# A change to a kernel

A Trainium2 kernel in Tile. Each change is traced through the code before it is run; then its result is given, and at the end why.

## The inputs

From the reference program:

~~~python
D_MODEL = 1024
BATCH = 1
SEQ = 512
DEPTH = 1
GRID_W = 64
HEAD_DIM = 64
N_Q_HEADS = 8
N_KV_HEADS = 2
Q_PER_KV = N_Q_HEADS // N_KV_HEADS
ATTN_WIDTH = N_Q_HEADS * HEAD_DIM
KV_WIDTH = N_KV_HEADS * HEAD_DIM
Q_BLOCK = 128
ROPE_THETA = 10000.0
AXIAL_DIM = HEAD_DIM // 2
SSD_D_INNER = D_MODEL
SSD_HEADDIM = 64
SSD_HEADS = SSD_D_INNER // SSD_HEADDIM
SSD_GROUPS = 2
SSD_HEADS_PER_GROUP = SSD_HEADS // SSD_GROUPS
SSD_STATE = 128
CONV_K = 5
CHUNK = 128
CONV_CH = SSD_D_INNER + 2 * SSD_GROUPS * SSD_STATE
N_BRANCH = 2
D_FF = ((8 * D_MODEL // 3 + 255) // 256) * 256
EPS = 1e-6
IN_SPLITS = (ATTN_WIDTH, KV_WIDTH, KV_WIDTH, SSD_D_INNER, CONV_CH, 2 * SSD_HEADS, N_BRANCH * D_MODEL)
D_IN_PROJ = sum(IN_SPLITS)
kernel_name = "hybrid_gqa_ssd_gated_sandwich_block"
_drawn_inputs = setup_inputs
def setup_inputs(seed: int = 0) -> dict:
    key = jax.random.key(seed)
    ks = jax.random.split(key, 24)
    L = DEPTH
    nrm = lambda k, shape, fan_in: jax.random.normal(k, shape, jnp.float32) * fan_in ** -0.5
    gain = lambda k, shape: 1.0 + 0.05 * jax.random.normal(k, shape, jnp.float32)
    dt0 = jnp.exp(jax.random.uniform(ks[6], (2, L, SSD_HEADS), jnp.float32, math.log(1e-3), math.log(1e-1)))
    dt_bias = dt0 + jnp.log(-jnp.expm1(-dt0))
    a_log = jnp.log(jax.random.uniform(ks[7], (2, L, SSD_HEADS), jnp.float32, 1.0, 16.0))
    return {
        "x": jax.random.normal(ks[0], (BATCH, SEQ, D_MODEL), jnp.float32),
        "w_in": nrm(ks[1], (L, D_MODEL, D_IN_PROJ), D_MODEL),
        "q_norm": gain(ks[2], (L, HEAD_DIM)),
        "k_norm": gain(ks[3], (L, HEAD_DIM)),
        "conv_w": nrm(ks[4], (L, CONV_K, CONV_CH), CONV_K),
        "conv_b": 0.02 * jax.random.normal(ks[5], (L, CONV_CH), jnp.float32),
        "dt_bias_f": dt_bias[0],
        "dt_bias_b": dt_bias[1],
        "a_log_f": a_log[0],
        "a_log_b": a_log[1],
        "d_skip": 1.0 + 0.1 * jax.random.normal(ks[8], (L, SSD_HEADS), jnp.float32),
        "ssd_norm": gain(ks[9], (L, SSD_D_INNER)),
        "w_attn_proj": nrm(ks[10], (L, ATTN_WIDTH, D_MODEL), ATTN_WIDTH),
        "w_ssd_proj": nrm(ks[11], (L, SSD_D_INNER, D_MODEL), SSD_D_INNER),
        "w_out": nrm(ks[12], (L, D_MODEL, D_MODEL), D_MODEL),
        "norm1_pre": gain(ks[13], (L, D_MODEL)),
        "norm1_post": gain(ks[14], (L, D_MODEL)),
        "norm2_pre": gain(ks[15], (L, D_MODEL)),
        "norm2_post": gain(ks[16], (L, D_MODEL)),
        "w_gate_up": nrm(ks[17], (L, D_MODEL, 2 * D_FF), D_MODEL),
        "w_down": nrm(ks[18], (L, D_FF, D_MODEL), D_FF),
    }
def setup_inputs(seed=0):
    import zlib
    import numpy as np
    out = dict(_drawn_inputs(seed))
    spreads = {}
    factors = {'q_norm': 8.0, 'k_norm': 8.0, 'conv_b': 2.845}
    for name, (base, spread) in spreads.items():
        noise = np.random.default_rng([zlib.crc32(name.encode()), seed]).standard_normal(out[name].shape)
        drawn = base * np.exp(spread * noise) if base else spread * noise
        out[name] = __import__('jax').numpy.asarray(drawn.astype(out[name].dtype))
    for name, factor in factors.items():
        out[name] = (out[name] * factor).astype(out[name].dtype)
    return out
~~~

## The kernel

This version passes the check below. Parts that the changes do not touch are left out, as marked.

~~~python
import numpy as np
from contextlib import ExitStack
from itertools import chain
import concourse.bass as bass
import concourse.tile as tile
from concourse import mybir
F32 = mybir.dt.float32
F32R = mybir.dt.float32r
BF16 = mybir.dt.bfloat16
I32 = mybir.dt.int32
U32 = mybir.dt.uint32
AF = mybir.ActivationFunctionType
ALU = mybir.AluOpType
AX = mybir.AxisListType
PSUM = bass.MemoryType.PSUM
DRAM = bass.MemoryType.DRAM
P = 128
D = 1024
S = 512
NT = S // P
KD = D // P
HD = 64
NQ = 8
NKV = 2
DFF = 2816
NF = DFF // P
EPS = 1e-6
NG = 2
XBH = 4
KVH = (0, 1, 3)
RBK = (5, 2)
RK = 5
XAT = (0, 0, 2, 4, 6, 8, 8, 8, 8)
WARM = 9
AHEAD = 2
C_TRIF, C_TRIB, C_ID, C_DEL, C_END = 0, 128, 256, 384, 392
R_DTB, R_AL, R_D, R_QK, R_END = 0, 32, 64, 80, 336
PAIRS = 8
NPLAIN = 3
class Halves:
    def __init__(self, tiles):
        self.tiles = tiles
    def __getitem__(self, at):
        p, c = at
        i = c.start // 512
        return self.tiles[i][p, c.start - 512 * i : c.stop - 512 * i]
class Block:
    def __init__(self, ctx, tc, a, out):
        self.tc, self.nc, self.a, self.out = tc, tc.nc, a, out
        self.V, self.A, self.G, self.T = tc.nc.vector, tc.nc.scalar, tc.nc.gpsimd, tc.nc.tensor
        pool = lambda name, bufs, **kw: ctx.enter_context(tc.tile_pool(name=name, bufs=bufs, **kw))
        self.cp = pool("cp", 1)
        self.tp = pool("tp", 6)
        self.wp = pool("wp", 3)
        self.mp = pool("mp", 1)
        self.ap = None
        self.early = ExitStack()
        self.bp = self.early.enter_context(tc.tile_pool(name="bp", bufs=4))
        self.sp = self.early.enter_context(tc.tile_pool(name="sp", bufs=1))
        self.pp = pool("pp", 2, space=PSUM)
        self.dp = pool("dp", 1, space=DRAM)
        self.n = 0
        self.wseq, self.wraw, self.wready = self.weights(), [], []
    def nm(self, s):
        self.n += 1
        return f"{s}_{self.n}"
    SLOTS = {"x": 14, "z": 8, "q": 15, "t": 17, "e": 17, "a": 4}
    def slot(self, tag, shape, dt=F32, name="s"):
        pool = {"t": self.mp, "a": self.ap}.get(tag, self.sp)
        return pool.tile([P] + list(shape), dt, tag=tag, name=self.nm(name), bufs=self.SLOTS[tag])
    def const(self, shape, dt=F32, name="c"):
        n = self.nm(name)
        return self.cp.tile(list(shape), dt, tag=n, name=n)
    def tiny(self, n, name="t", dt=F32):
        return self.tp.tile([P, 16], dt, tag=name, name=self.nm(name))[:, :n]
    def ps(self, tag):
        return self.pp.tile([P, 512], F32, tag=tag, name=self.nm(tag))
    def load(self, dst, src):
        self.nc.sync.dma_start(dst, src)
    def weights(self):
        a = self.a
        for k0, kn in ((0, 3), (3, 3), (6, 2)):
            yield a["w_kv"][:, k0 : k0 + kn, :], kn * 288, "d" if k0 == 6 else "v"
        for j in range(12):
            yield a["w_xbc"][j], 1024, "g" if j < 3 else "d"
        for n in range(2):
            for i in range(4):
                yield a["w_z"][n, i], 1024, "gv"[n]
        for j in range(2 * KD):
            yield a["w_g"][j], 1024, "v" if j < 2 else "d"
        for j in range(KD):
            yield a["w_ap"][j], 512, "g"
        for j in range(KD):
            yield a["w_sp"][j], 1024, "g"
        for j in range(KD):
            yield a["w_o"][j], 1024, "gggggvvv"[j]
    def wload(self):
        c = next(self.wseq, None)
        if c is not None:
            src, n, lo = c
            raw = self.wp.tile([P, 1024], F32, tag="raw", name=self.nm("raw"))
            self.load(raw[:, :n], src)
            self.wraw.append((raw, n, lo, src))
    def wnext(self, ahead=AHEAD):
        while len(self.wready) <= ahead and self.presplit():
            pass
        return self.wready.pop(0)
    def presplit(self):
        if not self.wraw:
            self.wload()
        if not self.wraw:
            return False
        raw, n, lo, src = self.wraw.pop(0)
        e = self.V if lo == "v" else self.G
        h, l = (self.wp.tile([P, 1024], F32R, tag=s, name=self.nm(s), bufs=4) for s in ("whi", "wlo"))
        self.A.copy(h[:, :n], raw[:, :n])
        if lo == "d":
            self.A.mul(l[:, :n], raw[:, :n], -1.0)
            self.G.dma_start(l[:, :n], src, accum_op=ALU.add)
        else:
            e.tensor_tensor(l[:, :n], raw[:, :n], h[:, :n].bitcast(F32), ALU.subtract)
        self.wready.append((h, l))
        return True
    def square_sum(self, dst, src, scale=1.0):
        j = self.tp.tile([P, 512], BF16, tag="junk", name=self.nm("junk"), bufs=1)
        self.A.activation(j, src, AF.Square, scale=scale, accum_out=dst)
    def row_rstd(self, ss, dst, sqrt=False):
        V = self.V
        s2 = ss.rearrange("p (t i) -> p t i", i=2)
        v = self.tiny(NT, "rv")
        V.tensor_tensor(v, s2[:, :, 0], s2[:, :, 1], ALU.add)
        V.tensor_scalar(v, v, 1.0 / D, EPS, ALU.mult, ALU.add)
        V.tensor_copy(dst, self.rsqrt(v, NT, sqrt))
        diag = self.slot("t", [NT, P], name="diag")
        V.tensor_tensor(diag, self.ident.unsqueeze(1).to_broadcast([P, NT, P]), dst.unsqueeze(2).to_broadcast([P, NT, P]), ALU.mult)
        return diag.rearrange("p t s -> p (t s)")
    def spread(self, diag, bank, tag):
        p = self.ps(bank)
        self.T.matmul(p, self.ones, diag, start=True, stop=True)
        row = self.slot(tag, [S], name="row")
        self.A.copy(row, p)
        return row
    def mm3(self, o, lh, ll, rh, rl, first, last):
        self.T.matmul(o, ll, rh, start=first, stop=False)
        self.T.matmul(o, lh, rl, start=False, stop=False)
        self.last_mm = self.T.matmul(o, lh, rh, start=False, stop=last)
    def hilo(self, hi, lo, src):
        self.last_hi = self.A.copy(hi, src)
        self.last_lo = self.V.tensor_tensor(lo, src, hi.bitcast(F32), ALU.subtract)
    def rsqrt(self, v, n, sqrt=False):
        V = self.V
        nv, y, t = (self.tiny(n, s) for s in ("rn", "ry", "rt"))
        V.tensor_scalar(nv, v, -0.5, None, ALU.mult)
        if sqrt:
            self.last_sqrt = self.A.activation(t, v, AF.Sqrt)
            V.reciprocal(y, t)
        return self.newton(v, nv, y, t, 1 if sqrt else 3)
    def newton(self, v, nv, y, t, steps):
        V = self.V
# ... lines 160 to 163 left out
        for _ in range(steps):
            if v.shape[-1] == 1:
                V.tensor_scalar(t, y, y, nv, ALU.mult, ALU.mult)
            else:
                V.tensor_tensor(t, y, y, ALU.mult)
                V.tensor_tensor(t, t, nv, ALU.mult)
            V.scalar_tensor_tensor(y, t, 1.5, y, ALU.add, ALU.mult)
        return y
    def rms_cols(self, halves, sqrt=False, scale=1.0):
        V, A = self.V, self.A
        ss = self.tiny(2, "ss")
        for i, h in enumerate(halves):
            self.square_sum(ss[:, i : i + 1], h, scale)
            if i == 0:
                V.tensor_scalar(ss[:, 0:1], ss[:, 0:1], 1.0 / D, EPS, ALU.mult, ALU.add)
        v = self.tiny(1, "rv")
        V.tensor_scalar(v, ss[:, 1:2], 1.0 / D, ss[:, 0:1], ALU.mult, ALU.add)
        return self.rsqrt(v, 1, sqrt)
    def gain(self, name, tag):
        g = []
        for i in range(2):
            t = self.slot(tag, [512], name="gn")
            self.load(t, self.a[name][i * 512 : i * 512 + 512].partition_broadcast(P))
            g.append(t)
        return g
    def setup(self):
# ... lines 190 to 193 left out
        raws = [self.wp.tile([P, 1024], F32, tag="raw", name=self.nm("raw")) for _ in range(3)]
        raws.append(Halves([self.slot("q", [512], name="raw") for _ in range(2)]))
        wh, wl = ([self.wp.tile([P, 1024], F32R, tag=n, name=self.nm(n), bufs=4) for _ in range(4)] for n in ("whi", "wlo"))
# ... lines 197 to 200 left out
        for k in range(KD):
            xT.append(self.slot("t", [S], name="xT"))
            self.load(xT[k], a["xT"][k * P : k * P + P])
            if k == 0:
                self.load(gcol, a["norm1_pre"])
            self.load(half(raws, k), a["w_q"][k // 2, :, k % 2 * 512 : k % 2 * 512 + 512])
            if k == 4:
                self.load(self.ident, a["cst"][:, C_ID : C_ID + P])
            for t, i in xs[XAT[k] : XAT[k + 1]]:
                self.load(x[t][i], a["x"][t * P : t * P + P, i * 512 : i * 512 + 512])
        for _ in range(3):
            self.wload()
# ... lines 213 to 216 left out
        with self.tc.manual_schedule(engines=engines):
# ... lines 218 to 223 left out
            for k in range(KD):
# ... lines 225 to 228 left out
                V.scalar_tensor_tensor(xl[k], xT[k], gcol[:, k : k + 1], xh[k].bitcast(F32), ALU.mult, ALU.subtract)
                last = (V if k < 1 else G).tensor_tensor(half(wl, k), half(raws, k), half(wh, k).bitcast(F32), ALU.subtract)
                for t, i in xs[XAT[k] : XAT[k + 1]]:
                    self.square_sum(ss[:, 2 * t + i : 2 * t + i + 1], x[t][i])
# ... lines 233 to 235 left out
            for k in range(KD):
                for t in range(NT):
                    tok = slice(t * P, t * P + P)
                    self.mm3(pq[t], xh[k][:, tok], xl[k][:, tok], half(wh, k), half(wl, k), k == 0, k == KD - 1)
                    if (k, t) == RBK:
                        T.matmul(rb, self.ones, diag, start=True, stop=True)
        self.hT = [[self.bp.tile([P, 4, S], F32R, tag="b8", name=self.nm("hT")) for _ in range(2)] for _ in range(2)]
# ... lines 243 to 254 left out
        with self.tc.issue_after(self.last_hi.ins):
            for t in range(NT):
                A.mul(q[t], pq[t], self.rstd[:, t : t + 1])
        self.load(cst[:, 0:C_ID], a["cst"][:, 0:C_ID])
        self.load(cst[:, C_DEL:C_END], a["cst"][:, C_DEL:C_END])
        self.identr = self.const([P, P], F32R, "identr")
        with self.tc.issue_after(last.ins):
            G.tensor_copy(self.identr, self.ident)
        self.rows = self.const([P, R_END], name="rows")
        self.load(self.rows, a["rows"].partition_broadcast(P))
        self.gssd = self.const([P, KD], name="gssd")
        self.load(self.gssd, a["ssd_norm"])
        self.cw = self.const([P, 12, 6], name="cw")
        self.load(self.cw, a["conv"])
        hr = self.slot("t", [4, 40], name="hr")
        self.hr = [hr[:, i] for i in range(4)]
# ... lines 271 to 273 left out
    def hk(self, T2, k, sl=slice(0, S)):
        return T2[0][k // 4][:, k % 4, sl], T2[1][k // 4][:, k % 4, sl]
    def rope_tables(self):
        V = self.V
        tab = self.slot("t", [2, NT, HD], name="tab")
        self.load(tab, self.a["rope"])
        cos, sin = tab[:, 0], tab[:, 1]
        gq = self.rows[:, R_QK : R_QK + 256].rearrange("p (i d) -> p i d", i=4)
# ... lines 282 to 288 left out
    def head_squares(self, src, i):
        sq = self.slot("t", [512], name="sq")
        self.A.activation(sq, src, AF.Square)
        self.V.tensor_reduce(self.hr[0][:, 8 * i : 8 * i + 8], self.hv(sq), AX.X, ALU.add)
    def head_rstd(self):
        ss, nv, y, t = self.hr
        self.V.tensor_scalar(ss, ss, 1.0 / HD, EPS, ALU.mult, ALU.add)
        self.V.tensor_scalar(nv, ss, -0.5, None, ALU.mult)
        self.newton(ss, nv, y, t, 3)
        self.hr = y
    def head_rope(self, src, cos, sin, nh):
        n = nh * HD
        h3 = lambda z: z.rearrange("p (h d) -> p h d", h=nh)
        v5 = lambda z: z.rearrange("p (h e b d) -> p h e b d", h=nh, e=2, b=2)
        b1, b2 = self.slot("t", [n], name="b1"), self.slot("t", [n], name="b2")
        for b in range(2):
            self.G.tensor_tensor(v5(b2)[:, :, :, b], v5(src)[:, :, :, 1 - b], sin(b), ALU.mult)
        self.V.tensor_tensor(h3(b1), h3(src), cos, ALU.mult)
        return b1, b2
    def head_norm(self, b1, b2, nh, r, e):
        h = b1.rearrange("p (h d) -> p h d", h=nh)
        self.V.tensor_tensor(b1, b1, b2, ALU.add)
        e.tensor_tensor(h, h, r.unsqueeze(2).to_broadcast([P, nh, HD]), ALU.mult)
        return h
    def trr(self, dst, src):
        self.T.transpose(dst.bitcast(F32R), src, self.identr)
    def qrope(self, q, t):
        tab = self.rs[:, 0, t].rearrange("p (e b d) -> p e b d", e=2, b=2)
        bb = self.head_rope(q, self.rc[:, 0, t].unsqueeze(1).to_broadcast([P, NQ, HD]),
                            lambda b: tab[:, :, b].unsqueeze(1).to_broadcast([P, NQ, 2, 16]), NQ)
        yield
        r = self.head_norm(*bb, NQ, self.hr[:, 8 * t : 8 * t + 8], self.G)
        yield
        for i in range(2):
            st = self.slot("t", [4, 2, HD], F32R, "stq")
            self.hilo(st[:, :, 0], st[:, :, 1], r[:, 4 * i : 4 * i + 4])
            self.stq[t].append(st)
        yield
    def q_transposed(self, h):
        p = self.ps("sb")
        for t in range(NT):
            self.trr(p[:, t * P : t * P + P], self.stq[t][h // 4][:, h % 4].rearrange("p e d -> p (e d)"))
        qT = self.slot("q", [S], F32R, "qT")
        (self.A.copy if h % 2 else self.V.tensor_copy)(qT, p)
        self.qT.append(qT)
    def kvproj(self):
# ... lines 335 to 341 left out
        self.vt = self.cp.tile([P, NT, NKV * HD], F32, tag="vt", name=self.nm("vt"))
# ... lines 343 to 345 left out
        for k in range(KD):
            for t, pk in enumerate(pks):
                hh, hl = self.hk(self.hT, k, slice(t * P, t * P + P))
                self.mm3(pk[:, :288], hh, hl, *w[k], k == 0, k == KD - 1)
        for t, pk in enumerate(pks):
            A.copy(kk[:, t], pk[:, :128])
# ... lines 352 to 354 left out
    def krope(self, kk):
        V, A = self.V, self.A
# ... lines 357 to 372 left out
    def k_transposed(self, half):
        for e in range(2):
            p = self.ps("sb")
            for i in range(4):
                self.trr(p[:, i * P : i * P + P], self.stk[half][e][:, i].rearrange("p e d -> p (e d)"))
            p4 = p.rearrange("p (t g s) -> p t g s", t=2, g=2)
            for g in range(NKV):
                dst = self.kT[g][e][:, half * 256 : half * 256 + 256].rearrange("p (t s) -> p t s", t=2)
                self.A.copy(dst, p4[:, :, g])
    def decays(self):
        V, A, T = self.V, self.A, self.T
        new = lambda name: self.const([P, NT, 32], name=name)
        packs = []
        def tmp(name):
            i = len(packs) % 4
            if i == 0:
                packs.append(self.slot("t", [4, NT, 32], name="dk"))
            else:
                packs.append(packs[-1])
            return packs[-1][:, i]
# ... lines 393 to 406 left out
        V.tensor_tensor(ln, ln, m, ALU.add)
        self.dt = dt = new("dt")
        V.scalar_tensor_tensor(dt, x, 0.0, ln, ALU.max, ALU.add)
        ea = self.rows[:, R_AL : R_AL + 32]
# ... lines 411 to 429 left out
        V.tensor_copy(f2(tot), p[:, 128:256])
        self.ecs, self.dec, self.wst = new("ecs"), new("dec"), new("wst")
        A.activation(self.ecs, fg, AF.Exp)
        A.activation(self.dec, tot, AF.Exp)
# ... lines 434 to 445 left out
        self.lT, self.rT = (self.cp.tile([P, NT, P], F32R, tag=n, name=self.nm(n)) for n in ("lT", "rT"))
# ... lines 447 to 453 left out
    def xbc(self, qs, kk, z):
# ... lines 455 to 458 left out
        def heads():
            self.head_squares(kk.rearrange("p t d -> p (t d)"), NT)
            self.head_rstd()
# ... lines 462 to 473 left out
        def silu():
            self.last_silu = A.activation(u[-1], u[-1], AF.Silu)
            if len(u) > 8:
                (self.BT if len(u) < 11 else self.CT).append(u[-1])
        engines = {getattr(mybir.EngineType, n) for n in ("PE", "Activation", "DVE", "Pool")}
        with self.tc.manual_schedule(engines=engines):
            for j in range(12):
# ... lines 481 to 487 left out
                for f in second:
                    f()
                un = self.slot("z" if j < 8 else "x", [S], name="u")
                A.activation(un, p, AF.Identity, bias=self.cw[:, j, 5:6], scale=self.cw[:, j, 2:3])
                if u:
# ... lines 493 to 506 left out
    def x_transposed(self, half, u, c):
        p = self.ps("sa")
        for i in range(4):
            self.T.transpose(p[:, i * P : i * P + P], u[4 * half + i][:, c * P : c * P + P], self.ident)
        self.A.copy(self.xs[c][half], p)
    def b_transposed(self, u):
        p = self.ps("sa")
        for c in range(NT):
            self.T.transpose(p[:, c * P : c * P + P], u[:, c * P : c * P + P], self.ident)
        b = self.slot("x", [NT, P], name="Bt")
        self.A.copy(b, p.rearrange("p (c n) -> p c n", c=NT))
        self.Bt.append(b)
    def chan_major(self, p, wh, wl, hT, sl=slice(0, S), ks=range(KD), first=True, last=True):
        ks = list(ks)
        for k in ks:
            hh, hl = self.hk(hT, k, sl)
            c = slice(k * P, k * P + P)
            self.mm3(p[:, sl], wh[:, c], wl[:, c], hh, hl, first and k == ks[0], last and k == ks[-1])
    def zproj(self):
        self.z = [[None, None] for _ in range(NT)]
        for n in range(2):
            w = [self.wnext(3 - i) for i in range(4)]
            for t in range(NT):
                p = self.ps("mm")
                for k in range(KD):
                    hh, hl = self.hk(self.hT, k, slice(t * P, t * P + P))
                    wh, wl = w[k // 2]
                    c = slice((k % 2) * 512, (k % 2) * 512 + 512)
                    self.mm3(p, hh, hl, wh[:, c], wl[:, c], k == 0, k == KD - 1)
                    if k == 3:
                        yield 2.6
# ... lines 538 to 541 left out
    def softmax_rows(self, h):
        V, A, T = self.V, self.A, self.T
# ... lines 544 to 560 left out
    def transpose_probs(self, prs):
        pt = []
        for k in range(NT):
            pp = self.ps("sb")
            for t in range(NT):
                self.T.transpose(pp[:, t * P : t * P + P], prs[t][:, k * P : k * P + P], self.ident)
            d = self.slot("t", [S], name="pt")
            (self.A.copy if k % 2 else self.V.tensor_copy)(d, pp)
            pt.append(d)
        return pt
# ... lines 571 to 593 left out
    def attn_proj(self):
        self.at = []
        for j in range(KD):
            wh, wl = self.wnext()
            p = self.ps("mm")
            for k in range(4):
                c = slice(k * P, k * P + P)
                self.mm3(p, wh[:, c], wl[:, c], *self.aT[k], k == 0, k == 3)
            at = self.slot("t", [S], name="at")
            self.A.copy(at, p)
            self.at.append(at)
    def spill(self, p):
        st = self.tp.tile([P, S], F32, tag="spill", name=self.nm("spill"), bufs=2)
        self.A.copy(st, p)
        n = self.nm("spd")
        d = self.dp.tile([P, S], F32, tag=n, name=n)
        self.load(d, st)
        return d
    def gates(self, js):
        for j in js:
            wh, wl = self.wnext()
            p = self.ps("mm")
            self.chan_major(p, wh, wl, self.hT)
            self.g_d[j] = self.spill(p)
            yield 5.2
    @staticmethod
    def hv(t):
        return t.rearrange("p (h d) -> p h d", h=8)
    def bch(self, t, c, d, g):
        return t[:, c, d * 16 + g * 8 : d * 16 + g * 8 + 8].unsqueeze(2).to_broadcast([P, 8, HD])
    def step(self, H, c, d, g):
        xw = self.slot("t", [512], name="xw")
        self.V.tensor_tensor(self.hv(xw), self.hv(self.xs[c][g]), self.bch(self.wst, c, d, g), ALU.mult)
        p = self.ps("sb")
        self.T.matmul(p, self.Bt[g][:, c], xw, start=True, stop=True)
        n = self.slot("t", [512], name="H")
        if H is None:
            self.A.copy(n, p)
        else:
            self.G.tensor_tensor(self.hv(n), self.hv(H), self.bch(self.dec, c, d, g), ALU.mult)
            self.V.tensor_tensor(n, n, p, ALU.add)
        return n
    def ssd_pre(self, c, g):
        V, A, T = self.V, self.A, self.T
# ... lines 638 to 649 left out
    def ssd_decay(self, c, g, b, cb):
        V, A, T = self.V, self.A, self.T
# ... lines 652 to 661 left out
        E = self.slot("t", [4, P], name="E")
# ... lines 663 to 667 left out
    def ssd_combine(self, c, g, yd, dcol, H):
        V, G, T = self.V, self.G, self.T
# ... lines 670 to 682 left out
    def ssd(self):
        V, T = self.V, self.T
# ... lines 685 to 694 left out
        def ahead(i):
            if i < len(units):
                c, g, b = units[i]
                if b == 0:
                    pre[c, g] = self.ssd_pre(c, g)
                E[i] = self.ssd_decay(c, g, b, pre[c, g][0])
# ... lines 701 to 718 left out
    def ssd_transposed(self):
        self.yT = [[self.bp.tile([P, 4, S], F32R, tag="b8", name=self.nm("yT")) for _ in range(2)] for _ in range(2)]
        for k in range(KD):
            p = self.ps(("sa", "sb")[k // 2 % 2])
            for c in range(NT):
                self.T.transpose(p[:, c * P : c * P + P], self.z[c][k // 4][:, (k % 4) * P : (k % 4) * P + P], self.ident)
            hi, lo = self.hk(self.yT, k)
            g = self.gssd[:, k : k + 1]
            self.A.mul(hi, p, g)
            self.V.scalar_tensor_tensor(lo, p, g, hi.bitcast(F32), ALU.mult, ALU.subtract)
    def y_rstd(self):
        diag = self.row_rstd(self.zss, self.rstd)
        self.ry = self.spread(diag, "sb", "t")
    def mix(self):
        V, A, G = self.V, self.A, self.G
        self.mT = []
        for j in range(KD):
# ... lines 736 to 743 left out
            for dst, src in ((ga, self.g_d[j]), (gs, self.g_d[KD + j])):
                self.load(dst, src)
            A.activation(ga, ga, AF.Sigmoid)
            A.activation(gs, gs, AF.Sigmoid)
# ... lines 748 to 754 left out
    def banks8(self):
        return [[self.ps(tag) for _ in range(2)] for tag in ("sa", "sb", "mm", "sc")]
    def token_major8(self, nk, ntail, lhs, epilogue):
        po = self.banks8()
        w = []
        def one(k, t, n):
            hh, hl = lhs(k)
            wh, wl = w[k]
            tok, c = slice(t * P, t * P + P), slice(n * 512, n * 512 + 512)
            self.mm3(po[t][n], hh[:, tok], hl[:, tok], wh[:, c], wl[:, c], k == 0, k == nk - 1)
        for k in range(nk):
            w.append(self.wnext())
# ... lines 767 to 779 left out
    def out_proj(self):
        V, A, G, T = self.V, self.A, self.G, self.T
        self.h2T = [[self.sp.tile([P, 4, S], F32R, tag="h", name=self.nm("h2T"), bufs=4) for _ in range(2)] for _ in range(2)]
        half = lambda i, t: [x[i][:, :, t * 256 : t * 256 + 256] for x in self.h2T]
        self.blk = {"A11": half(0, 0), "A12": half(1, 0), "A22": half(1, 1)}
        for n in ("R1", "R2", "R3", "R4"):
            self.blk[n] = [self.sp.tile([P, 4, 256], F32R, tag="R", name=self.nm(n), bufs=8) for _ in range(2)]
        g1, g2 = self.gain("norm1_post", "a"), self.gain("norm2_pre", "a")
        self.x2_d = []
        self.xss = self.const([P, 2 * NT], name="xss")
        plain = {}
        def blocks(m, t):
            ps = [self.ps(("sa", "sb", "mm", "sc")[t]) for _ in range(2)]
# ... lines 793 to 797 left out
            for i, p in enumerate(ps):
                if t < 2:
                    plain[t, i] = self.slot("e", [512], name="af")
                    A.copy(plain[t, i], p)
                else:
                    plain[t, i] = p
        def combine(t):
            a11, a12, a21, a22 = plain[t - 2, 0], plain[t - 2, 1], plain[t, 0], plain[t, 1]
            r = {n: self.slot("e", [512], name=n) for n in ("R3", "R2", "R1")}
            V.tensor_tensor(r["R3"], a11, a21, ALU.subtract)
# ... lines 808 to 812 left out
            for n, lo in (("R3", G), ("R4", V), ("R2", G), ("R1", V)):
                hi, l = (b[:, :, t % 2 * P : t % 2 * P + P] for b in self.blk[n])
                s4 = r[n].rearrange("p (k s) -> p k s", k=4)
                A.copy(hi, s4)
                lo.tensor_tensor(l, s4, hi.bitcast(F32), ALU.subtract)
        def epilogue(t, po):
            x = [self.slot("e", [512], name="xr") for _ in range(2)]
            for i in range(2):
                self.load(x[i], self.a["x"][t * P : t * P + P, i * 512 : i * 512 + 512])
            m = [self.slot("e", [512], name="m") for _ in range(2)]
            r = self.rms_cols(po, sqrt=True)
# ... lines 824 to 828 left out
            d = self.dp.tile([P, D], F32, tag=n, name=n)
            for i in range(2):
                self.load(d[:, i * 512 : i * 512 + 512], x[i])
            self.x2_d.append(d)
            for i in range(2):
                V.tensor_tensor(m[i], x[i], g2[i], ALU.mult)
            for i in range(2):
                self.square_sum(self.xss[:, 2 * t + i : 2 * t + i + 1], x[i])
            return lambda: blocks(m, t) if t != 2 else late.append((m, t))
        late = []
        rest = self.token_major8(KD, 4, lambda k: self.mT[k], epilogue)
        return (lambda: blocks(*late[0])), rest, combine
    def product(self, dst, w, a, start):
        ah, al = self.blk[a]
        for k in range(4):
            c = slice(k * P, k * P + P)
            for i, (x, y) in enumerate(((w[1][:, c], ah), (w[0][:, c], al), (w[0][:, c], ah))):
                self.T.matmul(dst, x, y[:, k], start=start and k == 0 and i == 0, stop=k == 3 and i == 2, skip_group_check=True)
    def ffn(self, blocks2, blocks3, combine):
        V, A, G = self.V, self.A, self.G
        self.act = []
        def raws(j):
            raw = [self.wp.tile([P, 1024], F32, tag="raw", name=self.nm("raw")) for _ in range(2)]
            for i in range(2):
                self.load(raw[i], self.a["w_gu"][j, :, 2 * i : 2 * i + 2, :])
            return raw
        def prepare_plain(j, wide=False):
            w = {}
            raw = raws(j)
            if wide:
                for i, names in enumerate((("B11", "B12"), ("B22", "B21"))):
                    hl = [self.wp.tile([P, 1024], F32R, tag=s, name=self.nm(s), bufs=4) for s in ("whi", "wlo")]
# ... lines 861 to 870 left out
        def plainly(p, w, u, sl):
            for i in range(2):
                wh, wl = w[f"B{i + 1}{u + 1}"]
                for k in range(4):
                    c = slice(k * P, k * P + P)
                    self.mm3(p[:, sl], wh[:, c], wl[:, c], self.h2T[0][i][:, k, sl], self.h2T[1][i][:, k, sl],
                             i == 0 and k == 0, i == 1 and k == 3)
        def prepare(j):
            wgu = self.a["w_gu"][j]
            raw = self.wp.tile([P, 1024], F32, tag="raw", name=self.nm("raw"))
            b11 = self.slot("e", [512], name="b11")
            p13 = self.wp.tile([P, 1024], F32, tag="raw", name=self.nm("raw"))
            self.load(p13, wgu[:, 0:2])
            self.load(b11, wgu[:, 0])
            self.load(raw, wgu[:, 2:4])
            G.dma_start(p13, wgu[:, 1:3], accum_op=ALU.add)
            b22, b21 = raw[:, :512], raw[:, 512:]
            w = {}
            def split(src, dst, lo):
                A.copy(dst[0], src)
                lo.tensor_tensor(dst[1], src, dst[0].bitcast(F32), ALU.subtract)
            w["B11"] = [self.slot("e", [512], F32R, "b11") for _ in range(2)]
            wide = [[self.wp.tile([P, 1024], F32R, tag=s, name=self.nm(s), bufs=4) for s in ("whi", "wlo")] for _ in range(3)]
# ... lines 894 to 905 left out
        spare = [self.cp.tile([P, S], F32, tag=tag, name=self.nm("act")) for tag in ("lT", "rT", "vt")]
        spare += [self.tp.tile([P, S], F32, tag="spill", name=self.nm("act"), bufs=2) for _ in range(2)]
        def activate(j, up, sign, g):
            V.tensor_tensor(g, g, rb, ALU.mult)
            A.activation(g, g, AF.Silu)
            act = self.slot("t", [S], name="act") if j < self.SLOTS["t"] else spare.pop(0)
            V.scalar_tensor_tensor(act, up, sign, g, ALU.mult, ALU.mult)
            self.act.append(act)
        def finish(j, w, u, x7, pw, g):
            self.product(u[:, :256], w["P1"], "R1", False)
            up = self.slot("e", [512], name="up")
            A.copy(up[:, :256], pw[:, :256])
            V.tensor_tensor(up[:, :256], up[:, :256], u[:, :256], ALU.add)
            V.tensor_tensor(up[:, 256:], x7, u[:, :256], ALU.add)
            activate(j, up, -1.0, g)
        first, whole = [], slice(0, S)
        for j in range(2):
            w = prepare_plain(j)
            ps = [self.ps("sa" if j == 0 else "sb") for _ in range(2)]
            for u in range(2):
                plainly(ps[u], w, u, slice(0, 256))
            first.append((w, ps))
            (blocks2, blocks3)[j]()
        last_hi = self.last_hi
        diag = self.row_rstd(self.xss, self.rstd, sqrt=True)
        with self.tc.issue_after(self.last_lo.ins):
            for t in (2, 3):
                combine(t)
        for j, (w, ps) in enumerate(first):
            for u in range(2):
                plainly(ps[u], w, u, slice(256, S))
            if j == 0:
                rb = self.spread(diag, "mm", "e")
        for j in range(NPLAIN):
            if j < 2:
                w, ps = first[j]
            else:
                with self.tc.issue_after(last_hi.ins):
                    w = prepare_plain(j, True)
                ps = [self.ps("sa") for _ in range(2)]
                for u in range(2):
                    plainly(ps[u], w, u, whole)
            g = self.slot("e", [512], name="g")
            V.tensor_tensor(g, ps[0], rb, ALU.mult)
            A.activation(g, g, AF.Silu)
            act = self.slot("t", [S], name="act")
            V.tensor_tensor(act, g, ps[1], ALU.mult)
            self.act.append(act)
        for j in range(NPLAIN, NF):
            with self.tc.issue_after(last_hi.ins):
                w = prepare(j)
            v, u = self.ps("sb"), self.ps("sa")
            self.product(v[:, :256], w["B21"], "A12", True)
            self.product(u[:, :256], w["B11"], "A11", True)
            if late:
                finish(*late)
            g = self.slot("e", [512], name="g")
            A.copy(g[:, :256], v[:, :256])
            V.tensor_tensor(g[:, :256], g[:, :256], u[:, :256], ALU.add)
            px, pw = self.ps("sc"), self.ps("mm")
            self.product(px[:, :256], w["P3"], "R3", True)
            x7 = self.slot("e", [256], name="x7")
            A.copy(x7, px[:, :256])
            self.product(pw[:, :256], w["B22"], "R4", True)
            self.product(u[:, :256], w["P2"], "R2", False)
            self.product(px[:, :256], w["P4"], "A22", False)
            A.copy(g[:, 256:], px[:, :256])
            V.tensor_tensor(g[:, 256:], g[:, 256:], u[:, :256], ALU.add)
            late = (j, w, u, x7, pw, g)
        return lambda: finish(*late)
    def mm3f(self, o, a, b, start=False):
        for i, (x, y) in enumerate(((a[1], b[0]), (a[0], b[1]), (a[0], b[0]))):
            self.T.matmul(o, x, y, start=start and i == 0, stop=i == 2, skip_group_check=True)
    def plain(self, k, t, n):
        ah, al, (wh, wl) = self.ops[k]
        tok, c = slice(t * P, t * P + P), slice(n * 512, n * 512 + 512)
        self.mm3f(self.bank[t, n], (ah[:, tok], al[:, tok]), (wh[:, c], wl[:, c]), k == 0)
    def down_operands(self, k, pool=None):
        ah, al = (pool.tile([P, S], F32R, tag="pa", name=self.nm("pa"), bufs=6) if pool else self.slot("a", [S], F32R, "pa")
                  for _ in range(2))
        self.hilo(ah, al, self.act[k])
        self.ops.append((ah, al, self.wnext()))
    def down_start(self, late):
        self.wseq = ((self.a["w_dn"][j], 1024, "v") for j in range(NF - 2 * PAIRS))
        self.bank, self.ops = {}, []
        for k in range(2):
            self.down_operands(k)
        for tag, n, ts in (("sc", 0, (2, 3)), ("sb", 0, (0, 1)), ("mm", 1, (0, 1)), ("sa", 1, (2, 3))):
            for t in ts:
                self.bank[t, n] = self.ps(tag)
                for k in range(2):
                    self.plain(k, t, n)
                if late:
                    late = late()
    def down(self, pool):
        V, A, G, T = self.V, self.A, self.G, self.T
        n0, wd, act = NF - 2 * PAIRS, self.a["w_dn"], self.act
        NG2 = PAIRS // 2
        new = lambda tag, shape, bufs, dt=F32: pool.tile([P] + shape, dt, tag=tag, name=self.nm(tag), bufs=bufs)
        chain = [new("ch", [2, 512], NG2) for _ in range(NG2)]
        p3 = [new("p3", [2, 512], NG2) for _ in range(NG2)]
        r1 = [new("r1", [256], PAIRS) for _ in range(PAIRS)]
        splits = [new("as", [2, 256], 10, F32R) for _ in range(10)]
        cs = [new("c", [512], 8) for _ in range(8)]
        def blk(g, k, n):
            j = n0 + k * PAIRS + 2 * g
            return wd[j : j + 2, :, n * 512 : n * 512 + 512].rearrange("k p c -> p k c")
        mm3, plain, bank = self.mm3f, self.plain, self.bank
        for k in range(1, n0):
            if k > 1:
                self.down_operands(k, pool)
                if k < n0 - 2:
                    for t, n in bank:
                        plain(k, t, n)
            if k == 1:
                gain = [new("gn", [512], 2) for _ in range(2)]
                for i in range(2):
                    self.load(gain[i], self.a["norm2_post"][i * 512 : i * 512 + 512].partition_broadcast(P))
            if k >= 2 and k - 2 < NG2:
                self.load(chain[k - 2], blk(k - 2, 0, 0))
        for t, n in reversed(bank):
            for k in (n0 - 2, n0 - 1):
                plain(k, t, n)
        c = {(t, 1): cs.pop() for t in (2, 3, 0, 1)}
        for (t, n), x in c.items():
            A.copy(x, bank[t, n])
        def wsplit(src):
            h, l = (self.wp.tile([P, 1024], F32R, tag=s, name=self.nm(s), bufs=4) for s in ("whi", "wlo"))
            src = src.rearrange("p k c -> p (k c)")
            A.copy(h, src)
            V.tensor_tensor(l, src, h.bitcast(F32), ALU.subtract)
            return h, l
        def asplit(src):
            t = splits.pop(0) if splits else new("as", [2, 256], 10, F32R)
            A.copy(t[:, 0], src)
            V.tensor_tensor(t[:, 1], src, t[:, 0].bitcast(F32), ALU.subtract)
            return t[:, 0], t[:, 1]
        def raw(g, k, n):
            t = self.wp.tile([P, 1024], F32, tag="raw", name=self.nm("raw")).rearrange("p (k c) -> p k c", k=2)
            self.load(t, blk(g, k, n))
            return t
        lo, hi = slice(0, 256), slice(256, S)
        a11, a12 = (lambda k: act[n0 + k][:, lo]), (lambda k: act[n0 + PAIRS + k][:, lo])
        a21, a22 = (lambda k: act[n0 + k][:, hi]), (lambda k: act[n0 + PAIRS + k][:, hi])
        stages = []
        def product(dst, b, a, start, after=None, sums=None, by_token=None, then=None):
            kept = []
            def prep(g):
                w = wsplit(b(g))
                for i in range(2):
                    kept.append((asplit(a(2 * g + i)), [y[:, i * 512 : i * 512 + 512] for y in w]))
                if after:
                    G.dma_start(chain[g], after(g), accum_op=ALU.add)
            def work(g):
                for k in (2 * g, 2 * g + 1):
                    x, wi = kept[k]
                    for t in range(1 if by_token else 2):
                        mm3(dst[t], [y[:, t * P : t * P + P] for y in x], wi, start and k == 0)
                    if sums:
                        sums(k)
                if g == NG2 - 1:
                    if by_token:
                        by_token()
                        for x, wi in kept:
                            mm3(dst[1], [y[:, P : 2 * P] for y in x], wi)
                    if then:
                        then()
            stages.extend((lambda g=g: prep(g), lambda g=g: work(g)) for g in range(NG2))
        def add(t, n, p, op=ALU.add):
            V.tensor_tensor(c[t, n], c[t, n], p, op)
        half = {}
        def begin(t, n):
            x = [new("x2", [512], 4) if t < 2 else self.slot("a", [512], name="x2") for _ in range(2)]
            for i in range(2):
                self.load(x[i], self.x2_d[t][:, i * 512 : i * 512 + 512])
            ss = self.tiny(2, "ss")
            self.square_sum(ss[:, 0:1], c[t, n], self.rstd[:, t : t + 1])
            V.tensor_scalar(ss[:, 0:1], ss[:, 0:1], 1.0 / D, EPS, ALU.mult, ALU.add)
            G.tensor_tensor(c[t, n], c[t, n], gain[n], ALU.mult)
            half[t] = x, ss
        def finish(t, n):
            x, ss = half[t]
            r2 = self.rstd[:, t : t + 1]
            self.square_sum(ss[:, 1:2], c[t, n], r2)
            (G if t < 2 else V).tensor_tensor(c[t, n], c[t, n], gain[n], ALU.mult)
            v = self.tiny(1, "rv")
            V.tensor_scalar(v, ss[:, 1:2], 1.0 / D, ss[:, 0:1], ALU.mult, ALU.add)
            r = self.rsqrt(v, 1, True)
            V.tensor_tensor(r, r, r2, ALU.mult)
            for i in (1 - n, n):
                V.scalar_tensor_tensor(c[t, i], c[t, i], r, x[i], ALU.mult, ALU.add)
                self.load(self.out[t * P : t * P + P, i * 512 : i * 512 + 512], c[t, i])
        u = [self.ps("sa") for _ in range(2)]
        a = [self.ps("mm") for _ in range(2)]
        x = [self.ps("sb") for _ in range(2)]
        v, y = [bank[t, 0] for t in (0, 1)], [bank[t, 0] for t in (2, 3)]
        def third_weights():
            for g in range(NG2):
                self.load(p3[g], blk(g, 0, 1))
                G.dma_start(p3[g], blk(g, 1, 1), accum_op=ALU.add)
        def sums2():
            for t in range(2):
                c[t, 0] = cs.pop()
                A.copy(c[t, 0], v[t])
                add(t, 0, u[t])
        def second(p):
            for t in range(2):
                add(2 + t, 1, p[t], ALU.subtract)
        def third():
            second(x)
            for t in range(2):
                begin(t, 0)
        def sums6():
            for t in range(2):
                c[2 + t, 0] = cs.pop()
                A.copy(c[2 + t, 0], u[t])
                add(2 + t, 1, u[t], ALU.subtract)
                add(t, 1, u[t], ALU.subtract)
                add(2 + t, 0, x[t])
                begin(2 + t, 1)
        def sums3():
            for t in range(2):
                add(t, 1, a[t], ALU.subtract)
        def last(t):
            add(t, 0, y[t - 2])
            finish(t, 0)
        between = {6: lambda: finish(0, 1), 7: lambda: finish(1, 1)}
        product(u, lambda g: chain[g], a11, True, lambda g: blk(g, 0, 1),
                lambda k: V.tensor_tensor(r1[k], a22(k), a21(k), ALU.subtract), then=third_weights)
        product(v, lambda g: raw(g, 1, 0), a12, False, None, lambda k: V.tensor_tensor(a21(k), a11(k), a21(k), ALU.subtract),
                then=sums2)
        product(a, lambda g: chain[g], lambda k: r1[k], True, lambda g: blk(g, 1, 1),
                lambda k: V.scalar_tensor_tensor(r1[k], r1[k], -1.0, a11(k), ALU.mult, ALU.subtract), then=lambda: second(a))
        product(x, lambda g: p3[g], a21, True, None,
                lambda k: V.scalar_tensor_tensor(a12(k), r1[k], -1.0, a12(k), ALU.mult, ALU.subtract), then=third)
        product(u, lambda g: chain[g], lambda k: r1[k], False, lambda g: blk(g, 1, 0), then=sums6)
        product(a, lambda g: raw(g, 1, 1), a12, False, then=sums3)
        product(y, lambda g: chain[g], a22, False, None, lambda k: between.get(k, int)(), lambda: last(2))
        stages[0][0]()
        for i, (_, work) in enumerate(stages):
            if i + 1 < len(stages):
                stages[i + 1][0]()
            work()
        last(3)
    @staticmethod
    def weave(main, main_us, fill, fill_us):
        done = at = 0.0
        for us in main:
            at += us
            while done / fill_us < at / main_us:
                n = next(fill, None)
                if n is None:
                    break
                done += n
        for _ in fill:
            pass
    def run(self):
        qs = self.setup()
        self.rope_tables()
        z = self.zproj()
        self.xbc(qs, self.kvproj(), z)
        self.g_d = [None] * (2 * KD)
        fill = chain(z, self.gates(range(NG)))
        decays = self.decays()
        next(decays)
        self.weave(self.attention(decays), 46.0, fill, 5.2 * (6 + NG))
        with self.tc.issue_after(self.last_exp.ins):
            for z in self.z:
                for i in range(2):
                    self.A.activation(z[i], z[i], AF.Silu)
        self.weave(self.ssd(), 41.0, self.gates(range(NG, 2 * KD)), 5.2 * (2 * KD - NG))
        self.ssd_transposed()
        self.attn_proj()
        self.mix()
        self.early.close()
        with self.tc.manual_schedule(engines={mybir.EngineType.PE}), \
                self.tc.tile_pool(name="la", bufs=1, reuse_waits="tile") as self.ap:
            with self.tc.tile_pool(name="lp", bufs=1, reuse_waits="tile") as self.sp:
                self.down_start(self.ffn(*self.out_proj()))
            with self.tc.tile_pool(name="lq", bufs=1, reuse_waits="tile") as pool:
                self.down(pool)
def shape_constants():
    i = np.arange(P)
    c = np.zeros((P, C_END), np.float32)
    c[:, C_TRIF : C_TRIF + P] = i[:, None] <= i[None, :]
    c[:, C_TRIB : C_TRIB + P] = i[:, None] >= i[None, :]
    c[:, C_ID : C_ID + P] = i[:, None] == i[None, :]
    c[:, C_DEL : C_DEL + 8] = ((i[:, None] % 64) // 4) % 8 == np.arange(8)[None, :]
    return c
def rope_tables():
    f = np.float32
    half = HD // 2
    inv = f(10000.0) ** (-np.arange(0, half, 2, dtype=f) / f(half))
    tok = np.arange(S)
    ang = [(tok // 64).astype(f)[:, None] * inv[None], (tok % 64).astype(f)[:, None] * inv[None]]
    cos = np.concatenate([np.cos(ang[0])] * 2 + [np.cos(ang[1])] * 2, 1)
    sin = np.concatenate([-np.sin(ang[0]), np.sin(ang[0]), -np.sin(ang[1]), np.sin(ang[1])], 1)
    lay = lambda tab: tab.reshape(NT, P, HD).transpose(1, 0, 2)
    return np.stack([lay(cos), lay(sin)], 1).astype(f)
def lay_out(inputs):
    g = {n: np.asarray(v)[0] for n, v in inputs.items()}
    w = g["w_in"]
    q, kv, z, xbc, dt, gt = (w[:, s] for s in (slice(0, 512), slice(512, 768), slice(768, 1792), slice(1792, 3328),
                                               slice(3328, 3360), slice(3360, 5408)))
    def rows(m, n, kk):
        K, N = m.shape
        return m.reshape(K // (P * kk), kk, P, N // n, n).transpose(3, 0, 2, 1, 4).reshape(N // n, K // (P * kk), P, kk * n)
    def pairs(m):
        gt, up = m[:NF], m[NF:]
        return np.stack([gt[..., :512], up[..., :512], up[..., 512:], gt[..., 512:]], 2)
    swap = np.arange(HD).reshape(2, 2, 16)[:, ::-1].reshape(HD)
    r = [g["dt_bias_f"], g["dt_bias_b"], g["a_log_f"], g["a_log_b"], g["d_skip"],
         g["q_norm"], g["q_norm"][swap], g["k_norm"], g["k_norm"][swap]]
    conv = np.concatenate([g["conv_w"], g["conv_b"][None]], 0)
    o = {
        "x": g["x"],
        "cst": shape_constants(),
# ... lines 1223 to 1237 left out
    for n in ("norm1_pre", "ssd_norm"):
        o[n] = g[n].reshape(KD, P).T
    for n in ("norm1_post", "norm2_pre", "norm2_post"):
        o[n] = g[n]
    return {n: np.ascontiguousarray(v) for n, v in o.items()}
def kernel(**inputs):
# ... lines 1244 to 1247 left out
    for n, v in lay_out(inputs).items():
        arrays[f"in_{n}"] = v
        a[n] = nc.dram_tensor(f"in_{n}", v.shape, mybir.dt.from_np(v.dtype), kind="ExternalInput").ap()
    out = nc.dram_tensor("out_0", (S, D), F32, kind="ExternalOutput").ap()
# ... lines 1252 to 1256 left out
~~~

## The check

Each version is built for the chip and then run in the instruction-level simulator with its race detector on. The run must end, and the outputs must be finite and agree with the reference within bounds. A version can fail by a data race, a semaphore race, a deadlock, NaN or inf, wrong values, a read of memory that it has not written, or a refusal by the build. The simulator fills memory that was never written with NaN and refuses most reads of bytes that still belong to an earlier tile. Tile gives a tile its slot at its first write; tiles of one tag take their slots in the order in which the code first writes them, while other ready work may be reordered; a deadlock over slots is found when the kernel is built.

## Change 1, to the kernel above

~~~diff
--- before.py
+++ after.py
@@ -35,7 +35,7 @@
 AHEAD = 2
 C_TRIF, C_TRIB, C_ID, C_DEL, C_END = 0, 128, 256, 384, 392
 R_DTB, R_AL, R_D, R_QK, R_END = 0, 32, 64, 80, 336
-PAIRS = 8
+PAIRS = 10
 NPLAIN = 3
 class Halves:
     def __init__(self, tiles):
@@ -1010,22 +1010,12 @@
         def blk(g, k, n):
             j = n0 + k * PAIRS + 2 * g
             return wd[j : j + 2, :, n * 512 : n * 512 + 512].rearrange("k p c -> p k c")
-        mm3, plain, bank = self.mm3f, self.plain, self.bank
-        for k in range(1, n0):
-            if k > 1:
-                self.down_operands(k, pool)
-                if k < n0 - 2:
-                    for t, n in bank:
-                        plain(k, t, n)
-            if k == 1:
-                gain = [new("gn", [512], 2) for _ in range(2)]
-                for i in range(2):
-                    self.load(gain[i], self.a["norm2_post"][i * 512 : i * 512 + 512].partition_broadcast(P))
-            if k >= 2 and k - 2 < NG2:
-                self.load(chain[k - 2], blk(k - 2, 0, 0))
-        for t, n in reversed(bank):
-            for k in (n0 - 2, n0 - 1):
-                plain(k, t, n)
+        mm3, bank = self.mm3f, self.bank
+        for g in range(NG2):
+            self.load(chain[g], blk(g, 0, 0))
+        gain = [new("gn", [512], 2) for _ in range(2)]
+        for i in range(2):
+            self.load(gain[i], self.a["norm2_post"][i * 512 : i * 512 + 512].partition_broadcast(P))
         c = {(t, 1): cs.pop() for t in (2, 3, 0, 1)}
         for (t, n), x in c.items():
             A.copy(x, bank[t, n])
@@ -1059,14 +1049,14 @@
             def work(g):
                 for k in (2 * g, 2 * g + 1):
                     x, wi = kept[k]
-                    for t in range(1 if by_token else 2):
+                    for t in range(1 if by_token and g >= NG2 - 4 else 2):
                         mm3(dst[t], [y[:, t * P : t * P + P] for y in x], wi, start and k == 0)
                     if sums:
                         sums(k)
                 if g == NG2 - 1:
                     if by_token:
                         by_token()
-                        for x, wi in kept:
+                        for x, wi in kept[2 * (NG2 - 4) :]:
                             mm3(dst[1], [y[:, P : 2 * P] for y in x], wi)
                     if then:
                         then()
@@ -1129,7 +1119,7 @@
         def last(t):
             add(t, 0, y[t - 2])
             finish(t, 0)
-        between = {6: lambda: finish(0, 1), 7: lambda: finish(1, 1)}
+        between = {8: lambda: finish(0, 1), 9: lambda: finish(1, 1)}
         product(u, lambda g: chain[g], a11, True, lambda g: blk(g, 0, 1),
                 lambda k: V.tensor_tensor(r1[k], a22(k), a21(k), ALU.subtract), then=third_weights)
         product(v, lambda g: raw(g, 1, 0), a12, False, None, lambda k: V.tensor_tensor(a21(k), a11(k), a21(k), ALU.subtract),
~~~

### Trace

1. The hunks in order.
   - `PAIRS = 10`: alters n0, NG2, the sizes of `chain`, `p3` and `r1`, the row indices in `blk`, and the `w_dn` range in `down_start`.
   - The loop over `range(1, n0)` and the reversed `plain` loop go, and with them the pool tag `pa` and the local `plain`. All `chain` loads and the `gain` loads are now plain statements.
   - `work`: the token-split applies only for `g >= NG2 - 4`, and the deferred pass runs over `kept[2 * (NG2 - 4) :]`.
   - `between` keys become 8 and 9.

2. Indices. NF = 22, so n0 = 22 − 20 = 2 and NG2 = 5. `blk(g, k, n)` starts at j = 2 + 10k + 2g: 2 for (0,0), 6 for (2,0), 20 for (4,1), whose slice 20:22 ends at NF. `a11` reads act[2..11] and `a12` reads act[12..21]. `self.act` has 22 entries, 17 in tag "t" and five from `spare` (lT, rT, vt, two spill). The last index 21 is appended by the late `finish`, which `down_start` calls through `late = late()` before `down` is traced. No index leaves its range.

3. Are the plain rows still covered exactly once? `down_start` yields `range(NF - 2 * PAIRS)` = rows 0 and 1, and `for k in range(2): self.down_operands(k)` takes both. First `wnext`: `presplit` succeeds twice, the third attempt finds `next(self.wseq, None)` empty and returns False, the loop ends, and one pair is popped. Second `wnext`: one is ready, `presplit` is False, and the other is popped. `pop(0)` never meets an empty list. Each of the eight banks then gets `self.plain(k, t, n)` for k = 0 (start) and k = 1.
   In the old code the trip k = 1 of `down` did no `plain`, and k = 2..5 did the rest. With n0 = 2 the removed reversed loop would only have repeated k = 0 (with start) and 1, so it can be left out. Rows 0 and 1 are plain; rows 2..21 go through the block products.

4. Names after the removal. `gain` is still defined ahead of `begin`, and its loads write both tiles before the read in `c[t, n], gain[n]`. `chain[g]` is written for g = 0..4 by `self.load(chain[g], blk(g, 0, 0))` before `prep(g)` reads it; under the old condition `k - 2 < NG2` the loads were spread over k = 2..5. The local `plain` has no remaining user in `down`.

5. Space in `lq`, per partition. Before: chain 4 × 4 KiB = 16, p3 16, r1 8 × 1 = 8, as 10 × 2 = 20, c 8 × 2 = 16, gn 4, x2 8, pa 6 × 2 = 12: 100 KiB. After: 20 + 20 + 10 + 20 + 16 + 4 + 8 = 98 KiB. The other pools do not change, so the demand falls by 2 KiB.

6. Is there a slot deadlock in the last product? There `by_token` is set. With five groups, deferring t = 1 for all of them would hold five `whi`/`wlo` pairs against `bufs=4`. The changed line gives `range(2)` at g = 0, so both banks of `y` consume its operands in `work(0)`. Groups 1..4 defer.
   Order by the driver: prep(1), work(0), prep(2), work(1), prep(3), work(2), prep(4), work(3), and then work(4). prep(4) needs a fifth `whi` slot, and the oldest is that of g = 0, whose last matmul was emitted in work(0), three stages earlier. The four held are g = 1..4: exactly four. For `as`: at prep(4) the held tiles are 2 × 4 = 8 of 10, and the two of g = 0 are free. prep(0) of this product displaces tiles of the sixth product that were already consumed. No cycle arises.

7. Does the deferred slice match? 2 × (5 − 4) = 2, so `kept[2:]` is k = 2..9. k = 0 and 1 got t = 1 in work(0), by `range(2)`. Each k thus reaches `dst[1]` once and `dst[0]` once. `by_token()` runs `last(2)`, reading y[0], after k = 9 has reached dst[0]; `last(3)` follows the whole stage list. For products without `by_token` the range is still 2. y[0] and y[1] are separate PSUM tiles with `start` False, adding to the plain sums in "sc".

8. The `between` keys. `sums(k)` is called for k = 0..9 in the last product. Keys 8 and 9 call finish(0, 1) and finish(1, 1) in its last group, as 6 and 7 did with eight pairs. Their input c[0,1] and c[1,1] was completed by `sums3` at the end of the sixth product, and `half[t]` was set by `begin(t, 0)` in `third`. All finishes are reached: (0,1), (1,1), (2,0), (3,0).

9. In-place operands with ten pairs. Product 1: `r1[k]` = a22 − a21. Product 2: a21 = a11 − a21. The prep of product 3 reads r1, written throughout product 1. `work` in product 3 rewrites r1[k] as −r1 − a11, after `asplit` of that k has been emitted; Tile orders write after read. Product 4 reads the a21 of product 2 and rewrites a12 as −r1 − a12, whose old value product 2 already split. Product 5 reads the new r1, product 6 the new a12, product 7 the untouched a22.
   The boundary case: prep(0) of product 5 comes before work(4) of product 4 and needs r1[0], r1[1], rewritten in work(0) of product 3. prep(0) of product 6 needs a12(0), a12(1), from work(0) of product 4. No prep asks for a k whose sum is later in the text.

10. The weight chain. For each of five groups `G.dma_start(chain[g], after(g), accum_op=ALU.add)` follows `wsplit`'s reads of that tile. The Trainium skill's DMA page warns that another accumulate's or a plain DMA's write that lands between an accumulate's read and its write of the same bytes is lost, and says to wait for the earlier DMA's semaphore; Tile tracks the tile's accesses and generates those waits. `third_weights` fills p3[0..4] by load, then accumulate into the same tile, likewise ordered. Casts are absent, and the accumulate is issued from GpSimd, where the skill requires it.

11. PSUM tags. u takes "sa" after `A.copy(x, bank[t, n])` of (2,1) and (3,1); a takes "mm" after the copies of (0,1), (1,1); x takes "sb" after `sums2` reads v. The PE order has v's product second and x's fourth, so the slots of "sb" are free by then. Dropping the four plain rows removes writers to these banks but no read. The skill's PSUM page says a matmul without `first_mm` adds where the bit is set: v and y start from `plain(0)` with start over all 512 columns, and no other tile shares those banks.

12. Do the early loads meet lp's memory? `lq` overlays `lp` with `reuse_waits="tile"`; its users, ffn's products and the late `finish`, are all earlier in the text and need nothing from `lq`. The two "a" pairs made by `down_operands` are last read in `down_start`, before `begin(2, 1)` asks for that tag again; four slots, four x2 tiles.

13. Numerics: the block scheme now covers 20 rows instead of 16, through the same hi/lo splits and one level of recursion, so the rounding error grows only slightly. The exact bound of the check is not printed.

14. Weighing. No fault was found. The riskiest new access is group 4's `whi`/`wlo` in the last product, taken from the slot of group 0; `range(1 if by_token and g >= NG2 - 4 else 2)` closes it, and `kept[2 * (NG2 - 4) :]` agrees with it. What is left is unseen placement and the numeric bound. The forecast is a pass.

Verdict before the run: it passes the check (chance of passing: 91 in 100).

### Result

The version passed the check.

## Why change 1 passed

A near version deadlocked:

~~~text
DeadlockException: Deadlock detected!
Tile whi_1710_8264 (needed by I-8266, InstTensorCopy from kernel.py::1025) is waiting for a slot of tag 'whi' of pool 'wp' (bufs=4); all of that tag's slots are held by whi_1694_8192, whi_1698_8216, whi_1702_8232, whi_1706_8248.
If the tiles on a line above must be live at the same time, raise bufs= for their tag or give some of them another tag.
  line 1242, in kernel: with tile.TileContext(nc) as tc, ExitStack() as ctx:
~~~

From that version to this one:

~~~diff
--- before.py
+++ after.py
@@ -1050,5 +1050,5 @@
                 for k in (2 * g, 2 * g + 1):
                     x, wi = kept[k]
-                    for t in range(1 if by_token else 2):
+                    for t in range(1 if by_token and g >= NG2 - 4 else 2):
                         mm3(dst[t], [y[:, t * P : t * P + P] for y in x], wi, start and k == 0)
                     if sums:
@@ -1057,5 +1057,5 @@
                     if by_token:
                         by_token()
-                        for x, wi in kept:
+                        for x, wi in kept[2 * (NG2 - 4) :]:
                             mm3(dst[1], [y[:, P : 2 * P] for y in x], wi)
                     if then:
~~~

The place most likely to break is the last product, the one called with `lambda: last(2)` as `by_token`. It leaves matmuls into `dst[1]` until all groups are done, so each group that defers keeps its `whi`/`wlo` pair live. `wsplit` takes them with `bufs=4`, and `PAIRS = 10` gives five groups.

In the near version `range(1 if by_token else 2)` deferred all five. `prep` of the fifth group then needed a slot that only matmuls later in the text would free, in the loop over `kept`. The message shows this: `whi_1710_8264` waits, and four tiles, `whi_1694_8192` to `whi_1706_8248`, hold every slot. The names step by four, which fits one group each (`whi`, `wlo`, two `as`); reading them as groups 0 to 4 of the last product is likely, since the message does not name the product.

Here `g >= NG2 - 4` makes group 0 use both banks in its own `work`, so its slot frees before `prep(4)` needs it. Groups 1 to 4 hold exactly four. `kept[2 * (NG2 - 4) :]` drops k = 0 and 1 from the deferred pass, so nothing is added twice. With eight pairs there were four groups, which fitted unaided. The deciding rule, a tile waiting for a slot of its tag, comes from the code's `bufs=4` and the message.

The trace in hindsight. Step 6 decided it: it counted five groups against four `whi` slots, found group 0 released in `work(0)`, and checked the `as` tiles too (eight held of ten). Step 7 closed the matching risk: k = 0 and 1 reach `dst[1]` once, k = 2 to 9 once in the deferred pass. Steps 2, 3 and 5 recount correctly: rows 2 to 21 in blocks, rows 0 and 1 plain, 100 KiB falling to 98 KiB.

Step 13 rested on a guess about rounding, since the bound is not printed; the pass settles that for the check's inputs. Steps 11 and 12 lean on `ffn` and `out_proj`, partly left out; the pass settles their placement in the simulator. No chip run is shown.

To carry over. When a change raises the number of groups in a product that defers part of its matmuls, count the operand tiles still awaiting the deferred pass against `bufs` of their tag, and check that the deferred pass covers exactly the items that were skipped.
